# A change to a kernel

A Trainium2 kernel in Tile. Each change is traced through the code before it is run; then its result is given, and at the end why.

## The inputs

From the reference program:

~~~python
D_MODEL = 1024
BATCH = 1
SEQ = 256
DEPTH = 2
DEC_BATCH = 1
DEC_SEQ = 1024
PAST_LEN = 256
GRID_W = 64
N_HEADS = 8
N_KV = 2
HEAD_DIM = 64
GQA_G = N_HEADS // N_KV
ATT_W = N_HEADS * HEAD_DIM
KV_W = N_KV * HEAD_DIM
WINDOW = 128
BLOCK = 128
ROPE_BASE = 10000.0
LRU_W = 512
LRU_BLOCKS = 8
LRU_BD = LRU_W // LRU_BLOCKS
LRU_CONV = 4
LRU_C = 8.0
FNET_GROUPS = 4
FNET_W = 512
FNET_GD = FNET_W // FNET_GROUPS
HY_W = 512
HY_ORDER = 2
HY_CONV = 3
HY_BANDS = 16
HY_EMB = 1 + 2 * HY_BANDS
HY_HID = 64
HY_FILT = 2 * HY_ORDER * HY_W
HY_DECAY_MIN = math.log(100.0) / 1.5
HY_DECAY_MAX = math.log(100.0) / 0.3
EVEN_IN = ATT_W + 2 * KV_W + 2 * LRU_W
EVEN_OUT = ATT_W + LRU_W
ODD_IN = FNET_W + (HY_ORDER + 1) * HY_W
ODD_OUT = FNET_W + HY_W
D_FF = 4 * D_MODEL
N_MOD = 6
N_EVEN = (DEPTH + 1) // 2
N_ODD = DEPTH // 2
EPS = 1e-6
NEG = -1e30
kernel_name = 'hybrid_diffusion_prefix_step'
~~~

The reference program's inputs, by name, type and shape:

~~~text
x_prompt: float32 [1, 256, 1024]
x_sample: float32 [1, 1024, 1024]
c: float32 [1, 1024]
cache_k: float32 [1, 1, 256, 2, 64]
cache_v: float32 [1, 1, 256, 2, 64]
state_lru: float32 [1, 1, 2, 512]
c_ctx: float32 [1024]
mod_w: float32 [2, 1024, 6144]
mod_b: float32 [2, 6144]
norm_mix: float32 [2, 1024]
norm_mlp: float32 [2, 1024]
norm_final: float32 [1024]
mlp_w1: float32 [2, 1024, 4096]
mlp_w2: float32 [2, 4096, 1024]
ev_w_in: float32 [1, 1024, 1792]
ev_w_out: float32 [1, 1024, 1024]
attn_sink: float32 [1, 8]
lru_conv_w: float32 [1, 4, 512]
lru_conv_b: float32 [1, 512]
lru_w_r: float32 [1, 2, 8, 64, 64]
lru_b_r: float32 [1, 2, 512]
lru_w_i: float32 [1, 2, 8, 64, 64]
lru_b_i: float32 [1, 2, 512]
lru_lambda: float32 [1, 2, 512]
od_w_in: float32 [1, 1024, 2048]
od_w_out: float32 [1, 1024, 1024]
hy_conv_w: float32 [1, 3, 1536]
hy_conv_b: float32 [1, 1536]
hy_w1: float32 [1, 33, 64]
hy_b1: float32 [1, 64]
hy_w2: float32 [1, 64, 64]
hy_b2: float32 [1, 64]
hy_w3: float32 [1, 64, 2048]
hy_freq: float32 [1, 2, 64]
hy_log_decay: float32 [1, 2048]
hy_bias: float32 [1, 2, 512]
~~~

## The kernel

This version passes the check below. Parts that the changes do not touch are left out, as marked.

~~~python
import contextlib
import math
import numpy as np
import concourse.bass as bass
from concourse import mybir
F32 = mybir.dt.float32
F32R = mybir.dt.float32r
AF = mybir.ActivationFunctionType
ALU = mybir.AluOpType
AX = mybir.AxisListType
PSUM = bass.MemoryType.PSUM
DRAM = bass.MemoryType.DRAM
D = 1024
LP = 256
LS = 1024
NT = LP + LS
KD = D // 128
CH = [(0, 256, 0), (256, 512, 1), (768, 512, 1)]
HC = [(0, 258), (258, 512), (770, 512)]
HW = 1282
SLOTS = 24
HSLOTS = 8
EPS = 1e-6
RC = math.sqrt(0.5)
MAGIC = 12582912.0
TWO_PI = 2.0 * math.pi
C1 = 6.28125
C2 = TWO_PI - C1
FWD = {0: 0, 4: 1, 1: 2, 2: 5, 3: 8}
INV = {0: 11, 4: 13, 1: 15, 2: 18, 3: 21}
NBLK = 24
def _hi(a):
    u = np.ascontiguousarray(a, dtype=np.float32).view(np.uint32).astype(np.uint64)
    u = (u + 0x7FF + ((u >> 12) & 1)) & 0xFFFFF000
    return u.astype(np.uint32).view(np.float32)
def _split(a):
    h = _hi(a.astype(np.float32))
    l = _hi((a - h.astype(np.float64)).astype(np.float32))
    return h, l
# ... lines 40 to 42 left out
    def ph(f0):
        return 2 * np.pi * b[:, None] * (f0 + 8 * f[None, :]) / 2048.0
    blocks = [None] * NBLK
    p0, p4 = ph(0)[:, :128], ph(4)[:, :128]
# ... lines 47 to 74 left out
def _const_arrays():
# ... lines 76 to 106 left out
    cs, sn = np.zeros((64, LS)), np.zeros((64, LS))
# ... lines 108 to 113 left out
    c["rope"] = np.stack([np.tile(cs, (2, 1)), np.tile(sn, (2, 1))], axis=1).astype(np.float32)
# ... lines 115 to 126 left out
def _pack(i):
    def A(x):
        return np.asarray(x)
# ... lines 130 to 139 left out
    def tiles(w):
        K, M = w.shape
        return w.reshape(K // 128, 128, M // 128, 128).transpose(2, 1, 0, 3).reshape(M // 128, 128, K)
# ... lines 143 to 160 left out
    def cht(v):
        return v.reshape(v.shape[:-1] + (v.shape[-1] // 128, 128))
# ... lines 163 to 192 left out
def f(ap):
    return ap.bitcast(F32)
def build(tc, a, out, dbg=None):
    nc = tc.nc
    V, S, G, T = nc.vector, nc.scalar, nc.gpsimd, nc.tensor
    ld = nc.sync.dma_start
    dbg = dbg or {}
    root = contextlib.ExitStack()
    cp = root.enter_context(tc.tile_pool(name="cp", bufs=1))
    tp = root.enter_context(tc.tile_pool(name="tp", bufs=4))
    wp = root.enter_context(tc.tile_pool(name="wp", bufs=2))
    gp = root.enter_context(tc.tile_pool(name="gp", bufs=SLOTS))
    dp = root.enter_context(tc.tile_pool(name="dp", bufs=1, space=DRAM))
    psum = {}
    def open_banks():
        st = contextlib.ExitStack()
        psum["b"] = st.enter_context(tc.tile_pool(name="pb", bufs=6, space=PSUM))
        psum["t"] = st.enter_context(tc.tile_pool(name="pt", bufs=2, space=PSUM))
        psum["st"] = st
    def slot(name, shape, dt=F32, tag="g"):
        return gp.tile(shape, dt, tag=tag, name=name, bufs=SLOTS if tag == "g" else HSLOTS)
    def tmp(name, shape=(128, 512)):
        return tp.tile(list(shape), F32, tag="t", name=name)
    def bank():
        return psum["b"].tile([128, 512], F32, tag="b", name="pb")
    def tbank():
        return psum["t"].tile([128, 512], F32, tag="t", name="pt")
    def const(name, shape):
        t = cp.tile(shape, F32, name="c_" + name)
        ld(t, a[name])
        return t
# ... lines 224 to 236 left out
    ones = cp.tile([128, 128], F32, name="ones")
    G.memset(ones, 1.0)
    kscr = dp.tile([2, 5, 2, 128, 1024], F32, name="kscr")
    kscp = dp.tile([2, 2, 2, 128, 512], F32, name="kscp")
    xscr = dp.tile([8, 128, NT], F32, name="xscr")
    bscr = dp.tile([2, 8, 128], F32, name="bscr")
    cscr = dp.tile([2, 1024], F32, name="cscr")
    qscr = dp.tile([4, 128, NT], F32, name="qscr")
    lscr = dp.tile([4, 2, 128, 1283], F32, name="lscr")
    xmid = dp.tile([8, 128, NT], F32, name="xmid")
    uscr = dp.tile([32, 128, NT], F32, name="uscr")
    yscr = dp.tile([8, 128, NT], F32, name="yscr")
    fscr = dp.tile([128, 10, 512], F32, name="fscr")
    x1scr = dp.tile([128, 10, 512], F32, name="x1scr")
    x2scr = dp.tile([4, 128, NT], F32, name="x2scr")
    def sub(eng, o, x, y):
        eng.tensor_tensor(o, x, y, ALU.subtract)
    def split(src, hi, lo, eng=None):
        S.copy(hi, src)
        sub(eng or V, lo, src, f(hi))
    def mm3(ps, seq):
        n = len(seq) * 3
        i = 0
        for (wh, wl), (mh, ml) in seq:
            for w, m in ((wh, mh), (wh, ml), (wl, mh)):
                T.matmul(ps, w, m, start=(i == 0), stop=(i == n - 1))
                i += 1
    st = slot("silu", [128, 8, 32])
    mod = [[cp.tile([128, 8, 2], F32, name=f"mod{l}{i}") for i in range(6)] for l in range(2)]
    macc = cp.tile([128, 6, 2, 8, 2], F32, name="macc")
    sg = cp.tile([128, 8, 2], F32, name="sg")
# ... lines 268 to 277 left out
    def modulation_pe(i, bk=tbank, tags=("wr",)):
        mss = []
        n = 0
        for jj in range(2):
            ps = None
            for h in range(2):
                for kk in range(2):
                    w = wp.tile([128, 4, 256], F32, tag=tags[n % len(tags)], name="mw")
# ... lines 286 to 304 left out
    def modulation(l, which):
        for hf in range(2):
            cb = cp.tile([128, 2, 512], F32, tag="cb", name="cb")
# ... lines 308 to 322 left out
        yield
    def drain(g):
        for _ in g:
            pass
    def pull(g, n=1):
        for _ in range(n):
            next(g, None)
    def mkcoef(name, l, sc, gi):
        t = cp.tile([128, 8, 2], F32, name=name)
        V.tensor_scalar(t, mod[l][sc], 1.0, None, ALU.add)
        V.tensor_tensor(t, t, gn[:, gi].unsqueeze(2).to_broadcast([128, 8, 2]), ALU.mult)
        return t
    def load_tab(cls, inv, where):
# ... lines 336 to 338 left out
        for i in range(nb):
            if where in "gh":
                t = slot("tab", [128, 2, 512], F32R, where)
            else:
                tag = ("wr", "wh", "wl")[i]
                t = wp.tile([128, 2, 512], F32R, tag=tag, name="tab")
# ... lines 345 to 347 left out
    def sp2(src, name, eng=None, tag="g"):
        hi, lo = slot(name + "h", [128, 2, 512], F32R, tag), slot(name + "l", [128, 2, 512], F32R, tag)
        split(src, hi, lo, eng)
        return hi, lo
# ... lines 352 to 354 left out
            def tb(blk, c0):
                return tab[blk][:, 0, kt * 256 + c0:kt * 256 + c0 + 128], tab[blk][:, 1, kt * 256 + c0:kt * 256 + c0 + 128]
# ... lines 357 to 366 left out
    def s4(name, tag="g"):
        return slot(name, [128, 2, 512], F32, tag)
    rcol = cp.tile([128, 2, 2, 4], F32, name="rcol")
# ... lines 370 to 405 left out
    def filt_begin(n):
        o = Filt()
        o.n, o.E, o.O, o.acc, o.w, o.s, o.tab = n, {}, {}, [None, None], {}, {}, {}
        o.ed = s4("ed")
        ld(o.ed, a["hld"][:, :, n].to_broadcast([128, 2, 512]))
        S.activation(o.ed, o.ed, AF.Exp)
        r = s4("w3r")
        ld(r, a["hw3"][:, :, n])
        o.w3 = sp2(r, "w3")
        return o
# ... lines 416 to 441 left out
    def filt_sq(o, q):
        L = 0 if q else 1
        for i, src in enumerate((o.E[q], o.O[q])):
            sq = s4("fsq")
            S.activation(sq, src, AF.Square)
            if o.acc[L] is None:
                o.acc[L] = sq
            else:
                (G if i and q % 2 == 0 else V).tensor_tensor(o.acc[L], o.acc[L], sq, ALU.add)
    def filt_stats(o):
# ... lines 452 to 458 left out
        w = tp.tile([128, 4, 8], F32, tag="fv", name="fv", bufs=1)
# ... lines 460 to 477 left out
    def filt_out(dst, cls, tab, Ar, Ai, nr):
        for ri in range(2):
            kt = slot("kt", [128, nr, 512])
            for m in range(nr):
                ps = bank()
                fwd_mm(ps, cls, tab, Ar, Ai, ri, m)
                S.copy(kt[:, m, :], ps)
            ld(dst[ri], kt.rearrange("p a b -> p (a b)"))
    def filt_pre(o, odd):
        E = V if o.n else G
# ... lines 488 to 507 left out
    def filt_s(o, cls):
        r, i = o.inp[cls] if cls < 5 else ((o.O if cls == 9 else o.E)[0], None)
        o.s[cls] = (sp2(r, "ar", None, "h"), sp2(i, "ai", V if o.n else G, "h") if i is not None else None)
    def filt_k(o, cls, tc_):
        Ar, Ai = o.s.pop(cls)
        if tc_ not in o.tab:
            o.tab = {tc_: load_tab(tc_, False, "w")}
        tab = o.tab[tc_]
        if cls < 5:
            nr = 1 if cls in (0, 4) else 2
            filt_out(kscr[o.n, cls, :, :, 0:512 * nr], cls, tab, Ar, Ai, nr)
        else:
            filt_out(kscp[o.n, tc_ // 4], tc_, tab, Ar, None, 1)
    class Norm:
        pass
    def norm_begin(coef, shift):
        s = Norm()
        s.coef, s.shift, s.acc, s.k, s.h = coef, shift, None, 0, []
        return s
    def norm_tile(s, k, x, defer=False):
        sq = slot("nsq", [128, NT], F32, "h" if defer else "g")
        S.activation(sq, x, AF.Square)
        if s.acc is None:
            s.acc = sq
        else:
            G.tensor_tensor(s.acc, s.acc, sq, ALU.add)
        s.x = getattr(s, "x", []) + [x]
        if s.coef is not None and not defer:
            norm_h(s, k)
    def norm_h(s, k):
        x = s.x[k]
        hi, lo = slot(f"hh{k}", [128, HW], F32R), slot(f"hl{k}", [128, HW], F32R)
        for si, (c0, d0, n) in enumerate(((0, 0, 256), (256, 258, 1024))):
            S.activation(hi[:, d0:d0 + n], x[:, c0:c0 + n], AF.Copy, scale=s.coef[:, k, si:si + 1])
            V.scalar_tensor_tensor(lo[:, d0:d0 + n], x[:, c0:c0 + n], s.coef[:, k, si:si + 1], f(hi[:, d0:d0 + n]), ALU.mult, ALU.subtract)
        split(s.shift[:, k, :], hi[:, 256:258], lo[:, 256:258])
        s.h.append((hi, lo))
    def norm_end(s):
        ps = tbank()
        for t in range(10):
            T.matmul(ps[:, t:t + 1], s.acc[:, 128 * t:128 * t + 128], ones[:, 0:1], start=True, stop=True)
        w = tp.tile([128, 3, 10], F32, tag="nv", name="nv", bufs=2)
        v, r, q = w[:, 0], w[:, 1], w[:, 2]
        V.tensor_scalar(v, ps[:, 0:10], 1.0 / D, EPS, ALU.mult, ALU.add)
        S.activation(r, v, AF.Sqrt)
        V.reciprocal(r, r)
        V.tensor_tensor(q, r, r, ALU.mult)
        V.tensor_tensor(q, q, v, ALU.mult)
        V.tensor_scalar(q, q, -0.5, 1.5, ALU.mult, ALU.add)
        V.tensor_tensor(r, r, q, ALU.mult)
        R = cp.tile([128, NT], F32, tag="R", name="R")
        for c0, N, _ in CH:
            nt, t0 = N // 128, c0 // 128
            dg = tmp("dg", (128, 4, 128))[:, 0:nt]
            V.tensor_tensor(dg, ident.unsqueeze(1).to_broadcast([128, nt, 128]),
                            r[:, t0:t0 + nt].unsqueeze(2).to_broadcast([128, nt, 128]), ALU.mult)
            p2 = tbank()
            T.matmul(p2[:, 0:N], ones, dg.rearrange("p a b -> p (a b)"), start=True, stop=True)
            S.copy(R[:, c0:c0 + N], p2[:, 0:N])
        return R
    def wload(src, n=1024):
        raw = wp.tile([128, 1024], F32, tag="wr", name="wr")[:, 0:n]
        ld(raw, src)
        hi = wp.tile([128, 1024], F32R, tag="wh", name="wh")[:, 0:n]
        lo = wp.tile([128, 1024], F32R, tag="wl", name="wl")[:, 0:n]
        split(raw, hi, lo)
        return hi, lo
    def proj(w, wofs, wstride, hs, cols, nk=8, order=None):
        ps = [bank() for _ in cols]
        order = order or range(nk)
        for ki, k in enumerate(order):
            sl = slice(wofs + wstride * k, wofs + wstride * k + 128)
            for pi, (wi, hi) in enumerate(((0, 0), (0, 1), (1, 0))):
                for c, (c0, N) in enumerate(cols):
                    T.matmul(ps[c][:, 0:N], w[wi][:, sl], hs[k][hi][:, c0:c0 + N],
                             start=(ki == 0 and pi == 0), stop=(ki == nk - 1 and pi == 2))
        return ps
    NC = [(c0, N) for c0, N, _ in CH]
    def bvec(ps):
        b = tp.tile([128, 2], F32, tag="bv", name="bv", bufs=4)
        S.copy(b, ps[0][:, 256:258])
        return b
    def evac(ps, R, dst, bias=True):
        b = bvec(ps)
        for c, (c0, N, s) in enumerate(CH):
            V.tensor_tensor(dst(c0, N), ps[c][:, 0:N], R[:, c0:c0 + N], ALU.mult)
        S.activation(dst(0, 256), dst(0, 256), AF.Identity, bias=b[:, 0:1])
        S.activation(dst(256, 1024), dst(256, 1024), AF.Identity, bias=b[:, 1:2])
    def update(ps, gate, m, xold, xnew):
        for c, (c0, N, s) in enumerate(CH):
            V.scalar_tensor_tensor(xnew[:, c0:c0 + N], ps[c][:, 0:N], gate[:, m, s:s + 1],
                                   xold[:, c0:c0 + N], ALU.mult, ALU.add)
    NH = NT // 2
    HN = [(0, 256), (256, 384)]
    def acc_part(s, m, x, c0, c1, sq, last):
        if m == 0:
            S.activation(s.acc[:, c0:c1], x[:, c0:c1], AF.Square)
        else:
            S.activation(sq, x[:, c0:c1], AF.Square)
            (V if last else G).tensor_tensor(s.acc[:, c0:c1], s.acc[:, c0:c1], sq, ALU.add)
    def rms_part(s, c0, c1, dg):
# ... lines 609 to 612 left out
        w = tp.tile([128, 3, 10], F32, tag="nv", name="nv", bufs=2)
# ... lines 614 to 629 left out
    LO, HI = slice(0, NH), slice(NH, NT)
    PIECES = ((0, 256, 0), (256, NH, 1))
# ... lines 632 to 650 left out
        def pair(k):
            return s.shift[:, k, 0:1], s.shift[:, k, 1:2]
# ... lines 653 to 660 left out
    def mlp(l, xt, s, filler, nxt, final=False):
        PRE = 2
        R, B, b_op, pair = s.R, s.B, s.b_op, s.pair
        lo, hi = LO, HI
        sh = tp.tile([128, 4, 4], F32, tag="sd", name="sd", bufs=1)
# ... lines 666 to 670 left out
        def after(ins, n):
            return tc.issue_after(ins[-n].ins) if len(ins) >= n else contextlib.nullcontext()
        nw = [0]
        def wtile(src):
            t = wp.tile([128, 2, 512], F32R, tag=("wh", "wl")[nw[0] % 2], name="wt")
            nw[0] += 1
            S.copy(t[:, 0], src)
            sub(V, t[:, 1], src, f(t[:, 0]))
            return t
        def wraw(i):
            r = wp.tile([128, 1024], F32, tag="wr", name="wr")
            ld(r, a["w1"][l, i])
            return r[:, 0:512], r[:, 512:1024]
# ... lines 684 to 700 left out
        def product(n, w):
            ps = [bank() for _ in HN]
            for k in range(4):
                for pi, (wi, hi_) in enumerate(((0, 0), (0, 1), (1, 0))):
                    for c, (c0, N) in enumerate(HN):
                        T.matmul(ps[c][:, 0:N], w[:, wi, 128 * k:128 * k + 128], B[n][k][:, hi_, c0:c0 + N],
                                 start=(k == 0 and pi == 0), stop=(k == 3 and pi == 2))
            return [(ps[c][:, 0:N], slice(c0, c0 + N), slice(NH + c0, NH + c0 + N)) for c, (c0, N) in enumerate(HN)]
        def p11(t, w):
            for p, h1, h2 in product("11", w):
                S.copy(t[:, h1], p)
        def p21(t, u0, w):
            for p, h1, h2 in product("21", w):
                V.tensor_tensor(u0[:, h1], t[:, h1], p, ALU.add)
# ... lines 715 to 727 left out
        for i in range(4):
# ... lines 729 to 731 left out
            E = G if i == 3 else V
# ... lines 733 to 751 left out
        def nextw():
            while len(queue) < 4:
                w = next(wg, None)
                if w is None:
                    break
                queue.append(w)
            return queue.pop(0)
# ... lines 759 to 787 left out
        def urow(r, i, tag):
            t = slot("ur", [128, NT], F32, "g")
            ld(t, uscr[r])
            uh, ul = slot("uh", [128, NT], F32R, tag), slot("ul", [128, NT], F32R, tag)
            split(t, uh, ul, G if i % 2 else V)
            return uh, ul
        us = [urow(i, 0, "g") for i in range(4)]
        xt = []
        def xin(n):
            while len(xt) < min(n, 8):
                x = slot(f"xm{l}{len(xt)}", [128, NT])
                ld(x, xmid[len(xt)])
                xt.append(x)
        for fc in range(8):
            nus = []
            if fc == 7 and final:
                break
            for cpair in range(4):
                w = wload(a["w2"][l, fc, cpair])
                for c2 in range(2):
                    m = 2 * cpair + c2
                    xin(m + 2)
                    ps = proj(w, 128 * c2, 256, us, NC, nk=4)
                    update(ps, mod[l][5], m, xt[m], xt[m])
                    if fc == 7:
                        norm_tile(nxt, m, xt[m])
                if fc < 7:
                    nus.append(urow(4 * fc + 4 + cpair, cpair, "gh"[(fc + 1) % 2]))
                pull(filler)
            us = nus
        drain(filler)
        if final:
            s = norm_begin(None, None)
            s.acc = slot("nacc", [128, NT])
            s.R = cp.tile([128, NT], F32, tag="R", name="R")
            def finish(c0, c1):
                yield from rms_part(s, c0, c1, slot("dg", [128, c1 - c0]))
                yield
                for m in range(8):
                    x = xt[m][:, c0:c1]
                    V.scalar_tensor_tensor(x, x, gn[:, 4, m:m + 1], s.R[:, c0:c1], ALU.mult, ALU.mult)
                    ld(out["y"][m, :, c0:c1], x)
                yield
            for c0, c1, cols in ((0, 768, ((0, 256, 0), (256, 512, 1))), (768, NT, ((768, 512, 1),))):
                for cpair in range(4):
                    w = wload(a["w2"][l, 7, cpair])
                    for c2 in range(2):
                        m = 2 * cpair + c2
                        ps = proj(w, 128 * c2, 256, us, [c[0:2] for c in cols], nk=4)
                        x = xt[m]
                        for c, (z0, N, si) in enumerate(cols):
# ... lines 839 to 843 left out
                fin = finish(c0, c1)
            drain(fin)
        return xt
    def even_in(s, R, filler):
# ... lines 848 to 863 left out
        S.activation(e, e, AF.Exp, scale=-1.0)
# ... lines 865 to 886 left out
        FW = slice(2, 1285)
        def T5(n, tag="g"):
            return slot(n, [128, W2], F32, tag)
        def pc(c0):
            return 2 + c0 if c0 == 0 else 5 + c0
        def pads(t):
            for z0, zn in ((0, 2), (258, 3), (1285, 1)):
                G.memset(t[:, z0:z0 + zn], 0.0)
        def stage_a(j):
# ... lines 896 to 900 left out
            xc = T5("xc")
            S.activation(xc[:, FW], xp[:, FW], AF.Identity, scale=cw[:, j, 2:3], bias=cb[:, j:j + 1])
            for k, sh in ((0, -2), (1, -1), (3, 1)):
                V.scalar_tensor_tensor(xc[:, FW], xp[:, 2 + sh:1285 + sh], cw[:, j, k:k + 1], xc[:, FW], ALU.mult, ALU.add)
            ld(lscr[j, 0], xc[:, FW])
            step()
            w = wload(a["evi"][2 * j + 1])
# ... lines 908 to 910 left out
            evac(ps, R, lambda c0, N: g[:, pc(c0):pc(c0) + N])
            ld(lscr[j, 1], g[:, FW])
            step()
        def stage_b(j, xc, g, banks):
            gt = {}
            for d in range(2):
                for t in range(2):
                    o = T5("gt", "h")
                    G.memset(o[:, 258:261], 0.0)
                    sl = slice((2 * d + t) * 128, (2 * d + t) * 128 + 128)
                    for c0, N, _ in CH:
                        p0 = pc(c0)
                        ps = banks()
                        T.matmul(ps[:, 0:N], gw[j // 2][:, j % 2, sl], xc[:, p0:p0 + N], start=True, stop=True)
                        S.activation(o[:, p0:p0 + N], ps[:, 0:N], AF.Tanh, scale=0.5, bias=(br, bi)[t][:, j, d:d + 1])
                        yield
                    gt[d, t] = o
            tns = []
            for d in range(2):
                r, gi = gt[d, 0], gt[d, 1]
                tn, a2 = T5("tn", "h"), T5("a2", "h")
                S.activation(tn[:, FW], r[:, FW], AF.Tanh, scale=sp3[:, j, d:d + 1], bias=sp3[:, j, d:d + 1])
                S.activation(r[:, FW], r[:, FW], AF.Exp, scale=nsp3[:, j, d:d + 1], bias=nsp3[:, j, d:d + 1])
                yield
                V.scalar_tensor_tensor(gi[:, FW], gi[:, FW], 1.0, xc[:, FW], ALU.add, ALU.mult)
                G.tensor_tensor(a2[:, FW], r[:, FW], r[:, FW], ALU.mult)
                yield
                V.scalar_tensor_tensor(tn[:, FW], a2[:, FW], 1.0, tn[:, FW], ALU.add, ALU.mult)
                tns.append(tn)
                yield
            if callable(g):
                g = g()
            t1 = T5("t1", "h")
            G.tensor_tensor(t1[:, FW], g[:, FW], g[:, FW], ALU.mult)
            yield
            V.tensor_scalar(t1[:, FW], t1[:, FW], 0.044715, 1.0, ALU.mult, ALU.add)
            yield
            G.tensor_tensor(t1[:, FW], t1[:, FW], g[:, FW], ALU.mult)
            yield
            for tn in tns:
                S.activation(tn[:, FW], tn[:, FW], AF.Sqrt, scale=0.25)
            S.activation(t1[:, FW], t1[:, FW], AF.Tanh, scale=math.sqrt(2.0 / math.pi))
            yield
            for d in range(2):
                aa, gi, tn = gt[d, 0], gt[d, 1], tns[d]
                V.tensor_tensor(gi[:, FW], gi[:, FW], tn[:, FW], ALU.mult)
                yield
                for p0, _, N in segs:
                    init = 0.0 if p0 == 2 else h0[:, j, d:d + 1]
                    sl = slice(p0, p0 + N) if d == 0 else slice(p0 + N - 1, p0 - 1, -1)
                    V.tensor_tensor_scan(tn[:, sl], aa[:, sl], gi[:, sl], init, ALU.mult, ALU.add)
                    if p0 == 2:
                        e = 1 if d else p0 + N - 1
                        e = p0 if d else p0 + N - 1
                        V.tensor_copy(lst[:, d, j:j + 1], tn[:, e:e + 1])
                yield
            G.tensor_tensor(tns[0][:, FW], tns[0][:, FW], tns[1][:, FW], ALU.add)
            V.scalar_tensor_tensor(t1[:, FW], t1[:, FW], 1.0, g[:, FW], ALU.add, ALU.mult)
            yield
            V.scalar_tensor_tensor(t1[:, FW], t1[:, FW], 0.5, tns[0][:, FW], ALU.mult, ALU.mult)
            for p0, c0, N in segs:
                ld(yscr[4 + j, :, c0:c0 + N], t1[:, p0:p0 + N])
            if j == 3:
                ld(out["lru_state"], lst)
            yield
        smask = [(i + 16) % 32 for i in range(32)]
        rope = []
        def roped(t):
            for s0 in (0, 512):
                c0 = 256 + s0
                q = t[:, c0:c0 + 512]
                r1, r2 = tmp("r1"), tmp("r2")
                V.stream_shuffle(r1, q, smask)
                G.tensor_tensor(r1, r1, rope[1][:, s0:s0 + 512], ALU.mult)
                V.tensor_tensor(r2, q, rope[0][:, s0:s0 + 512], ALU.mult)
                G.tensor_tensor(q, r1, r2, ALU.add)
        def qkv(i, dst):
            w = wload(a["evi"][8 + i])
            ps = proj(w, 0, 128, hs, HC)
            evac(ps, R, lambda c0, N: dst[:, c0:c0 + N])
        def lru_all():
            for j in range(4):
                xc = T5("xc", "h")
                ld(xc[:, FW], lscr[j, 0])
                def late(j=j):
                    g = T5("g", "h")
                    ld(g[:, FW], lscr[j, 1])
                    return g
                yield
                yield from stage_b(j, xc, late, tbank)
        la = lru_all()
        live = [False]
        def step():
            pull(filler, 3)
            if live[0]:
                pull(la, LSTEP)
        for j in range(4):
            stage_a(j)
            live[0] = True
        kk = slot("kk", [128, NT])
        qkv(0, kk)
        ld(out["k_state"], kk[:, 0:256])
        step()
        vr = slot("vraw", [128, NT])
        qkv(1, vr)
        step()
        ld(out["v_state"], vr[:, 0:256])
        vt = slot("vt", [128, 10, 128])
        for g0, gn_ in ((0, 4), (4, 4), (8, 2)):
            p = tbank()
            for b in range(gn_):
                T.transpose(p[:, 128 * b:128 * b + 128], vr[:, 128 * (g0 + b):128 * (g0 + b) + 128], ident)
            V.tensor_copy(vt[:, g0:g0 + gn_, :].rearrange("p a b -> p (a b)"), p[:, 0:128 * gn_])
        rope += [slot(f"rope{i}", [128, LS]) for i in range(2)]
        for i in range(2):
            ld(rope[i], a["rope"][:, i, :])
        roped(kk)
        for i in range(4):
            t = slot(f"q{i}", [128, NT])
            qkv(2 + i, t)
            roped(t)
            ld(qscr[i], t)
            step()
        drain(la)
        return kk, vt
    LSTEP = 13
    LAG = 3
    PVLAG = 1
    def attention(kk, vt, ps_s, ps_c, ps_t):
        cs = slot("cs", [128, 2, 512])
        ck, cvt = cs[:, 0, 0:256], cs[:, 0, 256:512].rearrange("p (a b) -> p a b", a=2)
        mask, sink = cs[:, 1, 0:256].rearrange("p (a b) -> p a b", a=2), cs[:, 1, 256:264]
        ld(ck, a["ck"])
        ld(cvt, a["cv"])
        ld(mask, a["mask"])
        ld(sink, a["sink"].to_broadcast([128, 8]))
        c2t = slot("c2t", [128, 2, 2, 256], F32R)
        k2, c2 = [], []
        for g in range(2):
            own, oth = slice(64 * g, 64 * g + 64), slice(64 - 64 * g, 128 - 64 * g)
            kx = [slot(f"k2{x}{g}", [128, NT], F32R) for x in "hl"]
            cx = [c2t[:, g, x] for x in range(2)]
            for src, dst in ((kk, kx), (ck, cx)):
                for o in (own, oth):
                    S.copy(dst[0][o, :], src[own, :])
                    sub(V, dst[1][o, :], src[own, :], f(dst[0][own, :]))
            k2.append(kx)
            c2.append(cx)
        nsink = cs[:, 1, 264:272]
        V.tensor_scalar(nsink, sink, -1.0, None, ALU.mult)
        def info(qb):
            t0 = qb * 128
            if qb < 2:
                return t0, 0, 256, False
            return t0, max(256, t0 - 128), min(NT, t0 + 256), True
        def tps():
            return ps_t.tile([128, 512], F32, tag="t", name="tps")
        o = [None] * 4
        def mods():
            for i in (4, 3):
                for _ in modulation_pe(i, tps, ("wr", "wr", "wh", "wl")):
                    for _ in range(5):
                        yield
        mods = mods()
        def prep(p):
            q = slot("q", [128, NT])
            ld(q, qscr[p])
            qs = [slot(f"qs{h}", [128, NT], F32R) for h in range(2)]
            for h in range(2):
                own, oth = slice(64 * h, 64 * h + 64), slice(64 - 64 * h, 128 - 64 * h)
                S.copy(qs[h][own], q[own])
                sub(V, qs[h][oth], q[own], f(qs[h][own]))
            return qs
        def st1(qb, p, qs):
            t0, w0, w1, ctx = info(qb)
            nw = w1 - w0
            tn = tp.tile([128, 16], F32, tag="tn", name="tn", bufs=8)
            mx, negm, ls, rl = tn[:, 0:4], tn[:, 4:6], tn[:, 6:12].rearrange("p (h c) -> p h c", h=2), tn[:, 12:14]
            s = ps_s.tile([128, 2, 512], F32, tag="s", name="s")
            for h in range(2):
                for i in range(2):
                    T.matmul(s[:, h, 0:nw], qs[h][:, t0:t0 + 128], k2[h][i][:, w0:w1], start=(i == 0), stop=(i == 1))
            if ctx:
                sc = ps_c.tile([128, 2, 256], F32, tag="c", name="sc")
                for h in range(2):
                    for i in range(2):
                        T.matmul(sc[:, h], qs[h][:, t0:t0 + 128], c2[h][i], start=(i == 0), stop=(i == 1))
                for do, e0, mi in ((t0 > 256, 0, 0), (t0 + 128 < NT, t0 + 128 - w0, 1)):
                    if do:
                        V.tensor_tensor(s[:, :, e0:e0 + 128], s[:, :, e0:e0 + 128],
                                        mask[:, mi].unsqueeze(1).to_broadcast([128, 2, 128]), ALU.add)
                V.tensor_reduce(mx[:, 2:4], sc, axis=AX.X, op=ALU.max)
            V.tensor_reduce(mx[:, 0:2], s[:, :, 0:nw], axis=AX.X, op=ALU.max)
            if ctx:
                V.tensor_tensor(mx[:, 0:2], mx[:, 0:2], mx[:, 2:4], ALU.max)
            V.scalar_tensor_tensor(negm, mx[:, 0:2], -0.125, nsink[:, 2 * p:2 * p + 2], ALU.mult, ALU.min)
            G.tensor_tensor(ls[:, :, 2], sink[:, 2 * p:2 * p + 2], negm, ALU.add)
            pr = slot("pr", [128, 2, 640])
            for h in range(2):
                S.activation(pr[:, h, 0:nw], s[:, h, 0:nw], AF.Exp, scale=0.125, bias=negm[:, h:h + 1], accum_out=ls[:, h, 0:1])
                if ctx:
                    S.activation(pr[:, h, nw:nw + 256], sc[:, h], AF.Exp, scale=0.125, bias=negm[:, h:h + 1], accum_out=ls[:, h, 1:2])
            S.activation(ls[:, :, 2], ls[:, :, 2], AF.Exp)
            if ctx:
                V.tensor_reduce(rl, ls, axis=AX.X, op=ALU.add)
            else:
                V.tensor_tensor(rl, ls[:, :, 0], ls[:, :, 2], ALU.add)
            V.reciprocal(rl, rl)
            n = nw + (256 if ctx else 0)
            G.tensor_tensor(pr[:, :, 0:n], pr[:, :, 0:n], rl.unsqueeze(2).to_broadcast([128, 2, n]), ALU.mult)
            return pr
        def st2(qb, p, pr):
# ... lines 1123 to 1126 left out
            for g0 in range(0, 2 * nk, 4):
                n = min(4, 2 * nk - g0)
                tp_ = tps()
                for i in range(n):
                    h, x = divmod(g0 + i, nk)
                    T.transpose(tp_[:, 128 * i:128 * i + 128], pr[:, h, 128 * x:128 * x + 128], ident)
                (V.tensor_copy if g0 == 4 else S.copy)(ptile[:, g0:g0 + n, :].rearrange("p a b -> p (a b)"), tp_[:, 0:128 * n])
            return ptile
        def st3(qb, p, ptile):
# ... lines 1136 to 1138 left out
            ops = tps()
            for x in range(nk):
                for h in range(2):
                    if x < nw // 128:
                        vsl = vt[:, w0 // 128 + x, 64 * h:64 * h + 64]
                    else:
                        vsl = cvt[:, x - nw // 128, 64 * h:64 * h + 64]
                    T.matmul(ops[64 * h:64 * h + 64, 0:128], vsl, ptile[:, h * nk + x, :], start=(x == 0), stop=(x == nk - 1))
            (S.copy if qb % 2 else V.tensor_copy)(o[p][:, t0:t0 + 128], ops[:, 0:128])
            if qb == 9:
                ld(yscr[p], o[p])
        pend, pv = [], []
        qs = prep(0)
        for p in range(4):
            o[p] = slot("o", [128, NT])
            for qb in range(10):
                pend.append((qb, p, st1(qb, p, qs)))
                if len(pend) > LAG:
                    x = pend.pop(0)
                    pv.append(x[0:2] + (st2(*x),))
                    if len(pv) > PVLAG:
                        st3(*pv.pop(0))
                pull(mods)
                if qb == 6 and p < 3:
                    nqs = prep(p + 1)
            qs = nqs
        for x in pend:
            pv.append(x[0:2] + (st2(*x),))
            st3(*pv.pop(0))
        for x in pv:
            st3(*x)
        drain(mods)
    def out_proj(wsrc, ys, l, xload, s, order):
        xt = [slot(f"x{l}{m}", [128, NT]) for m in range(8)]
        s.acc = slot("nacc", [128, NT], F32, "h")
        s.R = cp.tile([128, NT], F32, tag="R", name="R")
        prep = iter(())
        for h in range(2):
            for m in range(8):
# ... lines 1178 to 1182 left out
                for c, (c0, N) in enumerate(HN):
                    z = slice(NH * h + c0, NH * h + c0 + N)
                    si = 1 if h + c else 0
                    V.scalar_tensor_tensor(x[:, z], ps[c][:, 0:N], mod[l][2][:, m, si:si + 1], x[:, z], ALU.mult, ALU.add)
# ... lines 1187 to 1189 left out
                if h:
# ... lines 1191 to 1193 left out
                    else:
                        if m == 2:
                            prep = mlp_begin(s, xt)
                        pull(prep)
            S.activation(tp.tile([128, 1], F32, tag="dmy", name="dmy", bufs=1), s.acc[:, NH * h:NH * h + 1], AF.Sqrt)
            s.rms = rms_part(s, NH * h, NH * h + NH, sq[:, 1])
        drain(prep)
        return xt
    def odd_in(s, R, vt, h0):
        hs = s.h
        hys = cp.tile([128, 48], F32, name="hys")
        ld(hys, a["hys"])
        hy2 = cp.tile([128, 8, 2, 4], F32, name="hy2")
# ... lines 1207 to 1213 left out
        W2 = 1284
        vt += [s4(f"vt{q}") for q in range(5)]
        for i in list(range(8)) + list(range(12, 16)) + list(range(8, 12)):
            if i == 10:
# ... lines 1218 to 1220 left out
            if i < 12:
# ... lines 1222 to 1224 left out
                def pc(c0):
                    return 1 + c0 if c0 == 0 else 3 + c0
# ... lines 1227 to 1230 left out
                else:
                    parts = [(1, 257, [hy2[:, i - 4, 1, k:k + 1] for k in range(4)]), (259, 1283, [hy2[:, i - 4, 0, k:k + 1] for k in range(4)])]
                for p0, p1, cw in parts:
                    S.activation(u[:, p0:p1], xp[:, p0:p1], AF.Identity, scale=cw[1], bias=cw[3])
                    for k, sh in ((0, -1), (2, 1)):
                        V.scalar_tensor_tensor(u[:, p0:p1], xp[:, p0 + sh:p1 + sh], cw[k], u[:, p0:p1], ALU.mult, ALU.add)
            else:
                u = slot("u", [128, W2])
                def pc(c0):
                    return c0
# ... lines 1241 to 1246 left out
            for g0, gn_ in ((0, 2), (2, 4), (6, 4)):
                p = tbank()
                for b in range(gn_):
                    p0 = pc(128 * (g0 + b)) if g0 + b else pc(0)
                    if i < 12 and g0 + b == 1:
                        p0 = 129
                    T.transpose(p[:, 128 * b:128 * b + 128], u[:, p0:p0 + 128], ident)
                pv = p[:, 0:128 * gn_].rearrange("p (a b) -> p a b", b=128)
                if i < 4:
                    for b in range(0, gn_, 2):
                        S.copy(vt[(g0 + b) // 2][:, :, 128 * c:128 * c + 128], pv[:, b:b + 2])
                else:
                    t = tmp("ub", (128, 4, 128))[:, 0:gn_]
                    S.copy(t, pv)
                    ld((x1scr if i < 8 else fscr)[:, g0:g0 + gn_, 128 * c:128 * c + 128], t)
    def hyena(n, vt, Y):
        xp_, x = vt[0], vt[1:]
        bb = s4("bb")
        ld(bb.rearrange("p l c -> p (l c)"), bscr[n:n + 1].rearrange("o l p -> o (l p)").to_broadcast([128, 1024]))
# ... lines 1266 to 1268 left out
        def kload():
# ... lines 1270 to 1278 left out
            if cls == 0:
                k3 = slot("k3", [128, 512], F32, "h")
                S.copy(k3, k[:, 0])
                G.tensor_tensor(k3[0:1], k[0:1, 1], b[0:1], ALU.add)
                G.memset(k[0:1, 1], 0.0)
            kq.append((k[:, 0], k[:, 1], k3))
        def kprod(ps, m, P):
            kr, ki, k3 = kq.pop(0)
            t1, t2 = s4("kp1", "h"), s4("kp2", "h")
            xr, xi = ps
            V.tensor_tensor(t1[:, 0], xr, kr, ALU.mult)
            V.tensor_tensor(t1[:, 1], xi, ki, ALU.mult)
            V.tensor_tensor(t2[:, 0], xr, ki, ALU.mult)
            V.tensor_tensor(t2[:, 1], xi, k3, ALU.mult)
            G.tensor_tensor(t1[:, 0], t1[:, 0], t1[:, 1], ALU.subtract)
            G.tensor_tensor(t2[:, 0], t2[:, 0], t2[:, 1], ALU.add)
            split(t1[:, 0], P[0][:, m], P[1][:, m])
            split(t2[:, 0], P[2][:, m], P[3][:, m])
# ... lines 1297 to 1326 left out
        def B(cls, prompt=False):
# ... lines 1328 to 1331 left out
            if nr == 1:
                p2 = [slot(nm, [128, 2, 512], F32R) for nm in ("pr", "pi")]
                P = [p2[i // 2][:, i % 2].unsqueeze(1) for i in range(4)]
            else:
                P = [slot(nm, [128, 2, 512], F32R) for nm in ("prh", "prl", "pih", "pil")]
# ... lines 1337 to 1372 left out
        def cpy(d):
            return lambda b, ps: S.copy(d[:, b], ps)
        def pm(plus, minus, src):
            def e(b, ps):
                for o, op in ((minus, ALU.subtract), (plus, ALU.add))[::-1 if minus is src else 1]:
                    V.tensor_tensor(o[:, b], src[:, b], ps, op)
            return e
        def C(cls):
            tab = tabs["I", cls]
            P = spec.pop((cls, False))
# ... lines 1383 to 1411 left out
        def F(cls):
            tabs["F", cls] = load_tab(cls, False, "w")
        def I(cls):
            tabs["I", cls] = load_tab(cls, True, "w")
# ... lines 1416 to 1451 left out
    def gate0(Y):
        for q in range(5):
            gx = s4("gx")
            ld(gx, x1scr[:, 2 * q:2 * q + 2, :])
            (V if q % 2 else G).tensor_tensor(Y[q], Y[q], gx, ALU.mult)
    def gate1(Y):
        ys = [(slot(f"hyh{j}", [128, NT], F32R), slot(f"hyl{j}", [128, NT], F32R)) for j in range(4)]
        for q in range(5):
            gx = slot("gx", [128, 4, 256])
            ld(gx, x2scr[:, :, 256 * q:256 * q + 256].rearrange("c p t -> p c t"))
            (V if q % 2 else G).tensor_tensor(gx, Y[q].rearrange("p a (b t) -> p (a b) t", t=256), gx, ALU.mult)
            for ct in range(4):
                split(gx[:, ct, :], ys[ct][0][:, 256 * q:256 * q + 256], ys[ct][1][:, 256 * q:256 * q + 256])
        return ys
    def fnet():
# ... lines 1467 to 1474 left out
        t0, t1 = s4("ft0"), s4("ft1")
# ... lines 1476 to 1485 left out
        def fe_w(i):
            return fe[:, 0, 128 * i:128 * i + 128], fe[:, 1, 128 * i:128 * i + 128]
        def f1(ct):
            cs = slice(128 * ct, 128 * ct + 128)
            def sq(g, tb):
                return [((g[0][:, b, cs], g[1][:, b, cs]), (tb[:, 0, 256 * b:256 * b + 256], tb[:, 1, 256 * b:256 * b + 256])) for b in range(2)]
            pa = bank()
            mm3(pa[:, 0:256], sq(G0, tabs[0][0]))
            mm3(pa[:, 256:512], sq(G4, tabs[4][0]))
            pb_ = bank()
            mm3(pb_[:, 0:256], sq(A2, tabs[2][0]) + sq(I2, tabs[2][1]))
# ... lines 1497 to 1499 left out
            xh, xl = slot("xfh", [128, 1280], F32R), slot("xfl", [128, 1280], F32R)
            pav = pa.rearrange("p (c r f) -> p r c f", c=2, r=2)
            def ev(o, src, view=lambda z: z):
                S.copy(view(xh[:, o[0]:o[1]]), src)
                sub(V, view(xl[:, o[0]:o[1]]), src, view(f(xh[:, o[0]:o[1]])))
            def v2(z):
                return z.rearrange("p (c f) -> p c f", c=2)
# ... lines 1507 to 1512 left out
        def f2(ct, xh, xl):
# ... lines 1514 to 1522 left out
            u = slot("fu", [128, 640])
            S.copy(u[:, 0:512], pu)
            S.copy(u[:, 512:640], pq[:, 0:128])
            y = slot(f"fy{ct}", [128, NT])
            yS = y[:, 256:NT]
            def pm(dst_p, dst_m, uu, vv):
                V.tensor_tensor(dst_p, uu, vv, ALU.add)
                V.tensor_tensor(dst_m, uu, vv, ALU.subtract)
# ... lines 1531 to 1533 left out
            pm(y[:, 1:128], y[:, 255:128:-1], u[:, 513:640], pq[:, 129:256])
            S.copy(yS[:, 0:1], u[:, 0:1])
            S.copy(yS[:, 512:513], pq[:, 256:257])
            S.copy(y[:, 0:1], u[:, 512:513])
            S.copy(y[:, 128:129], pq[:, 258:259])
            ld(yscr[ct], y)
        prev = f1(0)
# ... lines 1541 to 1546 left out
    def split_all(src, nm):
        r = []
        for j in range(4):
            h, l = slot(f"{nm}h{j}", [128, NT], F32R), slot(f"{nm}l{j}", [128, NT], F32R)
            split(src[j], h, l, G if j % 2 else V)
            r.append((h, l))
        return r
    def dump(name, ts, cols=None):
        if name in dbg:
            for k, t in enumerate(ts):
                ld(dbg[name][k], t)
    with root:
        open_banks()
        def mods_pe():
            for i in (1, 0, 2):
                yield from modulation_pe(i)
        fill = mods_pe()
        fa = filt_begin(0)
        hst, ntn = hidden(fill)
        def gen(o):
            for q in range(5):
# ... lines 1568 to 1579 left out
        for _ in gen(fa):
            pull(fill, 3)
        drain(fill)
        fb = filt_begin(1)
        gb = gen(fb)
        n0 = norm_begin(mkcoef("cf0", 0, 1, 0), mod[0][0])
        nk = [0]
        def xnorm(n):
            for k in range(nk[0], nk[0] + n):
                x = slot("x0", [128, NT])
                ld(x, a["x"][k])
                norm_tile(n0, k, x)
            nk[0] += n
        def dft(o, fill):
            filt_s(o, 5)
            filt_s(o, 9)
            filt_pre(o, False)
            filt_k(o, 5, 0)
            filt_s(o, 0)
            filt_k(o, 9, 4)
            fill(0)
            filt_s(o, 4)
            filt_k(o, 0, 0)
            filt_s(o, 2)
            filt_pre(o, True)
            filt_k(o, 4, 4)
            fill(1)
            filt_s(o, 1)
            filt_k(o, 2, 2)
            fill(2)
            filt_s(o, 3)
            filt_k(o, 1, 1)
            fill(3)
            filt_k(o, 3, 3)
            fill(4)
        pull(gb)
        def fa_fill(i):
            if i == 0:
                filt_stats(fa)
            pull(gb, (1, 1, 1, 2, 0)[i])
        def fb_fill(i):
            xnorm((1, 2, 2, 2, 1)[i])
            if i == 2:
                filt_stats(fb)
        dft(fa, fa_fill)
        dft(fb, fb_fill)
        fill = iter(())
        kk, vt = even_in(n0, norm_end(n0), fill)
        drain(fill)
        psum["st"].close()
        with contextlib.ExitStack() as at:
            attention(kk, vt, *[at.enter_context(tc.tile_pool(name=f"pa{i}", bufs=2, space=PSUM)) for i in range(3)])
        open_banks()
        ys = [None] * 8
        for k in (4, 5, 6, 7, 0, 1, 2, 3):
            t = slot("yraw", [128, NT])
            ld(t, yscr[k])
            ys[k] = (slot(f"yh{k}", [128, NT], F32R), slot(f"yl{k}", [128, NT], F32R))
            split(t, *ys[k], G if k % 2 else V)
        dump("ya", [f(t[0]) for t in ys[:4]])
        dump("yl", [f(t[0]) for t in ys[4:]])
        n1 = norm_begin(mkcoef("cf1", 0, 4, 2), mod[0][3])
        xt = out_proj(a["evo"], ys, 0, lambda m: a["x"][m], n1, [4, 5, 6, 7, 0, 1, 2, 3])
        dump("xm0", xt)
        n2 = norm_begin(None, None)
        n2.coef, n2.shift = cp.tile([128, 8, 2], F32, name="cf2"), mod[1][0]
        def fill2():
            yield from modulation(0, (5,))
            yield from modulation(1, (1, 0, 2, 4, 3, 5))
            V.tensor_scalar(n2.coef, mod[1][1], 1.0, None, ALU.add)
            V.tensor_tensor(n2.coef, n2.coef, gn[:, 1].unsqueeze(2).to_broadcast([128, 8, 2]), ALU.mult)
# ... lines 1651 to 1653 left out
        dump("xl0", xt)
        vt, Y = [], []
        h0 = hyena(0, vt, Y)
        odd_in(n2, norm_end(n2), vt, h0)
        fn = fnet()
        pull(h0, 4)
        pull(fn)
        drain(h0)
        pull(fn)
        gate0(Y)
# ... lines 1664 to 1666 left out
        for _ in range(3):
            pull(h1)
            pull(fn)
        drain(fn)
        drain(h1)
        Y = Y1
        ysf = []
        for k in range(4):
            t = slot("yraw", [128, NT])
            ld(t, yscr[k])
            ysf.append((slot(f"fyh{k}", [128, NT], F32R), slot(f"fyl{k}", [128, NT], F32R)))
            split(t, *ysf[k], G if k % 2 else V)
        ysh = gate1(Y)
# ... lines 1680 to 1686 left out
_OUTS = {
# ... lines 1688 to 1692 left out
def kernel(**inputs):
# ... lines 1694 to 1700 left out
    for name, v in arrs.items():
        v = np.ascontiguousarray(v, dtype=np.float32)
        arrays[f"in_{name}_dram"] = v
        a[name] = nc.dram_tensor(f"in_{name}_dram", v.shape, F32, kind="ExternalInput").ap()
    for name, shape in _OUTS.items():
        out[name] = nc.dram_tensor(f"out_{name}_dram", shape, F32, kind="ExternalOutput").ap()
# ... lines 1707 to 1716 left out
~~~

## The check

Each version is built for the chip and then run in the instruction-level simulator with its race detector on. The run must end, and the outputs must be finite and agree with the reference within bounds. A version can fail by a data race, a semaphore race, a deadlock, NaN or inf, wrong values, a read of memory that it has not written, or a refusal by the build. The simulator fills memory that was never written with NaN and refuses most reads of bytes that still belong to an earlier tile. Tile gives a tile its slot at its first write; tiles of one tag take their slots in the order in which the code first writes them, while other ready work may be reordered; a deadlock over slots is found when the kernel is built.

## Change 1, to the kernel above

~~~diff
--- before.py
+++ after.py
@@ -1031,24 +1031,36 @@
             roped(t)
             ld(qscr[i], t)
             step()
-        drain(la)
-        return kk, vt
-    LSTEP = 13
+            if i == 2:
+                drain(la)
+                at = kprep(kk)
+                at.append(prep(0, "h"))
+        return vt, at
+    LSTEP = 60
     LAG = 3
     PVLAG = 1
-    def attention(kk, vt, ps_s, ps_c, ps_t):
-        cs = slot("cs", [128, 2, 512])
+    def prep(p, tag="g"):
+        q = slot("q", [128, NT])
+        ld(q, qscr[p])
+        qs = [slot(f"qs{h}", [128, NT], F32R, tag) for h in range(2)]
+        for h in range(2):
+            own, oth = slice(64 * h, 64 * h + 64), slice(64 - 64 * h, 128 - 64 * h)
+            S.copy(qs[h][own], q[own])
+            sub(V, qs[h][oth], q[own], f(qs[h][own]))
+        return qs
+    def kprep(kk):
+        cs = slot("cs", [128, 2, 512], F32, "h")
         ck, cvt = cs[:, 0, 0:256], cs[:, 0, 256:512].rearrange("p (a b) -> p a b", a=2)
         mask, sink = cs[:, 1, 0:256].rearrange("p (a b) -> p a b", a=2), cs[:, 1, 256:264]
         ld(ck, a["ck"])
         ld(cvt, a["cv"])
         ld(mask, a["mask"])
         ld(sink, a["sink"].to_broadcast([128, 8]))
-        c2t = slot("c2t", [128, 2, 2, 256], F32R)
+        c2t = slot("c2t", [128, 2, 2, 256], F32R, "h")
         k2, c2 = [], []
         for g in range(2):
             own, oth = slice(64 * g, 64 * g + 64), slice(64 - 64 * g, 128 - 64 * g)
-            kx = [slot(f"k2{x}{g}", [128, NT], F32R) for x in "hl"]
+            kx = [slot(f"k2{x}{g}", [128, NT], F32R, "h") for x in "hl"]
             cx = [c2t[:, g, x] for x in range(2)]
             for src, dst in ((kk, kx), (ck, cx)):
                 for o in (own, oth):
@@ -1058,6 +1070,9 @@
             c2.append(cx)
         nsink = cs[:, 1, 264:272]
         V.tensor_scalar(nsink, sink, -1.0, None, ALU.mult)
+        return [k2, c2, cvt, mask, sink, nsink]
+    def attention(vt, at, ps_s, ps_c, ps_t):
+        k2, c2, cvt, mask, sink, nsink, qs = at
         def info(qb):
             t0 = qb * 128
             if qb < 2:
@@ -1072,15 +1087,6 @@
                     for _ in range(5):
                         yield
         mods = mods()
-        def prep(p):
-            q = slot("q", [128, NT])
-            ld(q, qscr[p])
-            qs = [slot(f"qs{h}", [128, NT], F32R) for h in range(2)]
-            for h in range(2):
-                own, oth = slice(64 * h, 64 * h + 64), slice(64 - 64 * h, 128 - 64 * h)
-                S.copy(qs[h][own], q[own])
-                sub(V, qs[h][oth], q[own], f(qs[h][own]))
-            return qs
         def st1(qb, p, qs):
             t0, w0, w1, ctx = info(qb)
             nw = w1 - w0
@@ -1148,7 +1154,6 @@
             if qb == 9:
                 ld(yscr[p], o[p])
         pend, pv = [], []
-        qs = prep(0)
         for p in range(4):
             o[p] = slot("o", [128, NT])
             for qb in range(10):
@@ -1624,11 +1629,11 @@
         dft(fa, fa_fill)
         dft(fb, fb_fill)
         fill = iter(())
-        kk, vt = even_in(n0, norm_end(n0), fill)
+        vt, at_ = even_in(n0, norm_end(n0), fill)
         drain(fill)
         psum["st"].close()
         with contextlib.ExitStack() as at:
-            attention(kk, vt, *[at.enter_context(tc.tile_pool(name=f"pa{i}", bufs=2, space=PSUM)) for i in range(3)])
+            attention(vt, at_, *[at.enter_context(tc.tile_pool(name=f"pa{i}", bufs=2, space=PSUM)) for i in range(3)])
         open_banks()
         ys = [None] * 8
         for k in (4, 5, 6, 7, 0, 1, 2, 3):
~~~

### Trace

1. The diff, hunk by hunk.
- In `even_in`, the tail `drain(la)` moves into the `i` loop at `i == 2`. It is followed there by `at = kprep(kk)` and `at.append(prep(0, "h"))`. The return value becomes `vt, at`.
- `LSTEP` goes from 13 to 60. It is read by `step()` in `even_in` as `pull(la, LSTEP)`.
- `prep` leaves `attention` for `build` and gains a tag. `q` stays in tag "g"; the two `qs` tiles take the tag passed in.
- `kprep` holds the former head of `attention`. `cs`, `c2t` and the four `k2` tiles move from tag "g" (24 slots) to tag "h" (8 slots).
- `attention` unpacks seven values from `at`. The old inner `prep` and `qs = prep(0)` are removed.
- The caller's names change to `vt, at_`.

2. Names. `kprep` returns six items, `[k2, c2, cvt, mask, sink, nsink]`, and `append` adds the `qs` list, which makes seven. `k2, c2, cvt, mask, sink, nsink, qs = at` takes seven. `prep` and `kprep` are defined in `build` before the `with root:` block calls `even_in`, so both resolve. The later calls `prep(p + 1)` use the default tag "g", as before. In the caller, `at_` is a different name from the exit stack `at`. The names are consistent.

3. Tag "h" in the new place. `kprep` takes `cs` 1, `c2t` 1 and `k2` 4, and `prep(0, "h")` takes 2. The total is 8 with `HSLOTS = 8`. Before it, `drain(la)` has issued all of the LRU code, so the LRU's "h" tiles have their last accesses ahead in program order and can be released. Nothing printed in `attention` takes an "h" slot: `pr`, `o` and `q` are "g". The next printed "h" request is `s.acc = slot("nacc", ..., "h")` in `out_proj`, after the attention reads. Shapes: `k2` has 1280 columns and `cs` and `c2t` have 1024, while the LRU tiles of the same tag already reach column 1285, so these tiles add nothing to the slot size. The count is exact and closes.

4. Tag "g" at `i == 2` and `i == 3`. Live are 16 tiles `hh`/`hl`, `kk`, `vt`, two `rope`, the projection tile `t`, `q` of `prep`, and the `silu` tile, which `modulation_pe` still reads in `attention`. That is 23 of 24. `kk` is last read in `kprep`. It fits.

5. Is `qscr[0]` written before `prep(0, "h")` loads it? `ld(qscr[i], t)` for `i = 0` is issued two trips earlier, and `qscr` is a tile whose write-then-read Tile orders. `roped(kk)` stands before the `i` loop, so `kprep(kk)` reads the rotated keys. Both close by program order.

6. New operands in `kprep`. The `S.copy` and `sub(V, ...)` lines are the old ones with other slots, all in SBUF. The two SBUF inputs of `sub`, `src[own]` and `dst[0][own]`, start on the same partition, hence in one quadrant. That is the placement the Trainium skill asks for in its VectorE page. No new operand rule is touched.

7. Now `LSTEP = 60`. How far does `la` advance per step, and does it stay behind `stage_a`? Yields per channel tile `j`:
- `lru_all` after the `xc` load: 1.
- `stage_b` gates: 2 × 2 × 3 chunks = 12, total 13.
- Two decay rounds of 3: total 19.
- Four yields for `t1`, from the `g` multiply to the Tanh: total 23.
- Two scan rounds of 2: total 27.
- The sum: 28. The end: 29.

So pull 29j+1 loads `lscr[j, 0]`, and pull 29j+20 executes `g = g()`, which loads `lscr[j, 1]`.

8. The old schedule, as a check of the count. `live[0]` is set after `stage_a(0)`. `stage_a(1)` steps to pulls 13 and 26. `stage_a(2)` steps to 39 and 52, which covers pull 30 (`lscr[1, 0]`) and pull 49 (`lscr[1, 1]`), both stored in `stage_a(1)`. `stage_a(3)` steps to 65 and 78, which covers pull 59 (`lscr[2, 0]`) and pull 78 (`lscr[2, 1]`), stored in `stage_a(2)`. The step after `qkv(0, kk)` reaches 91 and pull 88 (`lscr[3, 0]`). Thirteen keeps every load behind its store.

9. The new schedule. The first live step is the one in `stage_a(1)` directly after `ld(lscr[j, 0], xc[:, FW])` with `j = 1`. Stored by then are `lscr[0, 0]`, `lscr[0, 1]` and `lscr[1, 0]`. That step runs `pull(la, 60)`:
- Pulls 1 to 29: `j = 0`. The `g` load at pull 20 reads `lscr[0, 1]`, which is stored.
- Pull 30: loads `lscr[1, 0]`, stored just before.
- Pull 49: `late` runs `ld(g[:, FW], lscr[j, 1])` with `j = 1`. The store `ld(lscr[j, 1], g[:, FW])` of `stage_a(1)` comes after this step, following the second `wload`.
- Pull 59: `ld(xc[:, FW], lscr[j, 0])` with `j = 2`. `stage_a(2)` has not been called.
- Pull 60: a gate matmul on that `xc`.

10. Could something hold the loads back? `pull` is `for _ in range(n): next(g, None)` with no test of `j`. `step()` tests only `live[0]`. Tile draws its dependencies from accesses already issued, so a load issued before its store becomes the earlier access, and the later store waits for the load. `lscr` is one fresh DRAM tile, and the printed code has no other writer of `lscr[1, 1]` or `lscr[2, 0]`. Lines 896 to 900 are left out, but they belong to `stage_a(j)` for the current `j` and stand before the quoted store; an unseen store of channel 2 there is not something the printed lines suggest.

11. The second step of `stage_a(1)` goes on to pull 116 at once. It runs channels 2 and 3 to the end, including `lscr[2, 1]`, `lscr[3, 0]` and `lscr[3, 1]`, all unwritten. The late `drain(la)` at `i == 2` then finds the generator empty, so no later reload repairs this.

12. Where does it show? The load of `lscr[1, 1]` covers bytes that no instruction has written, and the simulator holds NaN there. The first reader is the load `ld(g[:, FW], lscr[j, 1])` itself, and behind it `G.tensor_tensor(t1[:, FW], g[:, FW], g[:, FW], ALU.mult)`. If the run went on past the load, the NaN would pass through `t1` into `yscr[5]`, and channel 2's `xc` would poison its scans and `out["lru_state"]`. No slot cycle arises from it: the load depends on no later store, and "h" peaks at 4 `gt`, 2 `tn`, `g` and `t1`, which is 8. No race arises either, since the later stores are ordered after the loads.

13. Weighing. Moving `cs`, `c2t`, `k2` and `qs` to "h" closes with exactly eight slots. The `LSTEP = 60` line is a fault on every schedule, because it fixes program order: the LRU generator overtakes its producer and reads scratch DRAM never written. The forecast is a failure by a read of unwritten memory, first at `lscr[1, 1]`. The same fault could instead be reported as the NaN it carries, which is the second candidate.

Verdict before the run: it reads memory that it has not written, or goes out of bounds (chance of passing: 3 in 100).

### Result

The version produced NaN or inf.

~~~text
NonfiniteError: lscr_96 has 164224 nan elements, 100%
~~~

## Trying a fix

Step 9 found this fault. The message names `lscr_96`, the scratch tile, and its 164224 NaN elements are 128 × 1283, one whole `[128, 1283]` plane. That fits the early load of `lscr[1, 1]` at pull 49, brought by `LSTEP = 60`; the message prints no plane index. The repair must keep every load behind its store.

~~~diff
--- before.py
+++ after.py
@@ -1037,5 +1037,5 @@
                 at.append(prep(0, "h"))
         return vt, at
-    LSTEP = 60
+    LSTEP = 13
     LAG = 3
     PVLAG = 1
~~~

At 13, cumulative pulls 13, 26, 39, 52, 65, 78, 91 keep loads 30, 49, 59, 78 and 88 behind their stores; load 107 comes in the step after `qkv(1, vr)`. The 116 pulls end at `i == 0`, so the early `kprep` and `prep` stay. The new risk is a slot cycle: "h" needs exactly eight slots there, and "g" 23 of 24. Both counts close, so a pass is likely. Chance of passing: 90 in 100.

The patched version passed the check.

The run confirms that `LSTEP = 13`, with the early `kprep` and `prep(0, "h")` kept, passes the check; the patched version was not run on a chip. The patch cures the fault and gives up only the faster pulling of `la`; `pull` still has no guard. The forecast's "load 107 comes in the step after `qkv(1, vr)`" is false: that step ends at 104, and load 107 comes in the step at `i == 0`.

## Why change 1 failed

The rule comes from the code: `step()` runs `pull(la, LSTEP)`, and `pull` never asks whether the producer has stored its channel. Before the change only the pull count protected the loads: at 13, pull 49 falls in `stage_a(2)` and pull 59 in `stage_a(3)`.

A chip would be harmed too (not run): a load issued before its store would fetch whatever the DRAM held.

The trace in hindsight. Steps 7 and 9 decided it, and the old schedule of step 8 holds. That step omits the load of `lscr[3, 1]`, which is pull 107, long after its store in `stage_a(3)`.

The ranking in step 13 missed: "The forecast is a failure by a read of unwritten memory", with the NaN as second candidate. The run reported the NaN.

The result answers step 10's doubt about the left-out lines only in part: nothing had written the slice that the message reports. It does not show which slice it was, so it does not by itself rule out an unseen store of channel 2. That the moved tiles fit tag "h", as step 3 counted, is supported by the patched version, which keeps them.

To carry over. When a change raises how far a consumer generator is pulled per step, number its yields and compare each scratch load with the program position of the store it needs, at the first step that pulls it.
